# A change to a kernel

A Trainium2 kernel in raw Bass. Each change is traced through the code before it is run; then its result is given, and at the end why.

## The inputs

From the reference program:

~~~python
D_MODEL = 1024
BATCH = 1
SEQ = 512
DEPTH = 2
MLA_HEADS = 8
MLA_Q_LORA = 256
MLA_KV_LORA = 128
MLA_NOPE = 64
MLA_ROPE = 32
MLA_V = 64
SWA_HEADS = 8
SWA_KV_HEADS = 2
SWA_HEAD_DIM = 64
SWA_WINDOW = 128
SB_HEADS = 8
SB_HEAD_DIM = 64
D_FF = 4 * D_MODEL
BLOCK = 128
ROPE_THETA = 10000.0
EPS = 1e-6
N_BRANCHES = 3
MIX_A = MLA_HEADS * MLA_V
MIX_B = SWA_HEADS * SWA_HEAD_DIM
MIX_C = SB_HEADS * SB_HEAD_DIM
SPLIT_SIZES = (
    MLA_Q_LORA, MLA_KV_LORA, MLA_ROPE,
    SWA_HEADS * SWA_HEAD_DIM, SWA_KV_HEADS * SWA_HEAD_DIM, SWA_KV_HEADS * SWA_HEAD_DIM,
    SB_HEADS * SB_HEAD_DIM, SB_HEADS * SB_HEAD_DIM, SB_HEADS * SB_HEAD_DIM,
    N_BRANCHES * D_MODEL,
)
IN_WIDTH = sum(SPLIT_SIZES)
SPLIT_POINTS = [int(v) for v in np.cumsum(SPLIT_SIZES)[:-1]]
kernel_name = "hybrid_mla_swa_sinks_stickbreak_gated"
_drawn_inputs = setup_inputs
def setup_inputs(seed: int = 0) -> dict:
    key = jax.random.key(seed)
    ks = jax.random.split(key, 24)
    f32 = jnp.float32
    def dense(k, fan_in, fan_out):
        return jax.random.normal(k, (DEPTH, fan_in, fan_out), f32) * fan_in ** -0.5
    def gain(k, n):
        return 1.0 + 0.05 * jax.random.normal(k, (DEPTH, n), f32)
    x = jax.random.normal(ks[0], (BATCH, SEQ, D_MODEL), f32)
    start = jax.random.randint(ks[1], (BATCH, 1), 0, 1024, dtype=jnp.int32)
    positions = start + jnp.arange(SEQ, dtype=jnp.int32)[None, :]
    return {
        "x": x,
        "positions": positions,
        "g_mix_pre": gain(ks[2], D_MODEL),
        "w_in": dense(ks[3], D_MODEL, IN_WIDTH),
        "b_gate": 0.02 * jax.random.normal(ks[4], (DEPTH, N_BRANCHES * D_MODEL), f32),
        "g_q_lat": gain(ks[5], MLA_Q_LORA),
        "g_kv_lat": gain(ks[6], MLA_KV_LORA),
        "w_uq": dense(ks[7], MLA_Q_LORA, MLA_HEADS * (MLA_NOPE + MLA_ROPE)),
        "w_ukv": dense(ks[8], MLA_KV_LORA, MLA_HEADS * (MLA_NOPE + MLA_V)),
        "swa_sinks": 0.5 * jax.random.normal(ks[9], (DEPTH, SWA_HEADS), f32),
        "w_o_mla": dense(ks[10], MIX_A, D_MODEL),
        "w_o_swa": dense(ks[11], MIX_B, D_MODEL),
        "w_o_sb": dense(ks[12], MIX_C, D_MODEL),
        "w_out": dense(ks[13], D_MODEL, D_MODEL),
        "g_mix_post": gain(ks[14], D_MODEL),
        "g_mlp_pre": gain(ks[15], D_MODEL),
        "w_up": dense(ks[16], D_MODEL, D_FF),
        "w_down": dense(ks[17], D_FF, D_MODEL),
        "g_mlp_post": gain(ks[18], D_MODEL),
    }
def setup_inputs(seed=0):
    import zlib
    import numpy as np
    out = dict(_drawn_inputs(seed))
    spreads = {}
    factors = {'b_gate': 7.508, 'g_q_lat': 5.988, 'g_kv_lat': 3.084, 'swa_sinks': 7.632}
    for name, (base, spread) in spreads.items():
        noise = np.random.default_rng([zlib.crc32(name.encode()), seed]).standard_normal(out[name].shape)
        drawn = base * np.exp(spread * noise) if base else spread * noise
        out[name] = __import__('jax').numpy.asarray(drawn.astype(out[name].dtype))
    for name, factor in factors.items():
        out[name] = (out[name] * factor).astype(out[name].dtype)
    return out
~~~

## The kernel

This version passes the check below. Parts that the changes do not touch are left out, as marked.

~~~python
from contextlib import ExitStack
import concourse.bass as bass
import numpy as np
from concourse import mybir
ALU = mybir.AluOpType
ACT = mybir.ActivationFunctionType
F32 = mybir.dt.float32
F32R = mybir.dt.float32r
I32 = mybir.dt.int32
P = 128
DEPTH, D, SEQ = 2, 1024, 512
HEADS, HEAD = 8, 64
ROPE_DIM, Q_LORA, KV_LORA = 32, 256, 128
D_FF = 4096
# ... lines 15 to 18 left out
KT = D // P
NB = SEQ // P
PAIRS = HEADS // 2
CH = KT * P
GROUPS = D_FF // D
RING = 4
HALF = 5
ALL, HALF_A, HALF_B = slice(0, SEQ), slice(0, SEQ // 2), slice(SEQ // 2, SEQ)
HALVES = (HALF_A, HALF_B)
def order():
# ... lines 29 to 47 left out
    for p in range(PAIRS):
        more = p + 1 < PAIRS
# ... lines 50 to 57 left out
    def halved(*name):
        return [e for t in range(HALF) for e in own(*name, t)] \
            + [((*name, t, h), (*name, t)) for h in range(2) for t in range(HALF, KT)]
    seq += halved("out")
    seq += [e for t in range(KT) for e in own("up", 0, t)]
    for g in range(GROUPS):
        if g + 1 < GROUPS:
            seq += [e for t in range(KT) for e in own("up", g + 1, t)]
        seq += [e for t in range(KT) for e in own("down", g, t)] if g + 1 < GROUPS else halved("down", g)
    return seq
ORDER = order()
T = {tile: k for k, (tile, _) in enumerate(ORDER)}
TILES = len(T)
C = {}
for _, _chunk in ORDER:
    if _chunk and _chunk not in C:
# ... lines 74 to 80 stand in the diff
WIDTH = [4 * P if name == ("mla_v",) else (3 - name[1] % 2) * P if name[0] == "mla" else CH for name in C]
OUT_CHUNKS = [C["out", t] for t in range(KT)]
SIDE = [("latent", 2), ("up", 0, 2)]
FIRST = [(0, 1), (1, 2), (2, 4), (4, 8)]
APART = [("mla_k", 0)] + [("mla_v", j) for j in range(NB - 1)]
G = {tile: k for k, tile in enumerate(tile for tile in T if tile not in SIDE + APART)}
V_PRE, V_GATE, V_Q, V_KV, V_POST, V_MPRE, V_MPOST, V_SINK = 0, 8, 32, 34, 35, 43, 51, 59
# ... lines 88 to 104 left out
CAUSAL_COLS, BANDED_COLS = 1280, 896
POST, MPRE, MPOST = range(3)
SQUARES = 2 * KT - HALF
SQUARED_AT = (0, SQUARES, SQUARES + KT)
SUMMED_AT = (0, SQUARES - 2, SQUARES - 2 + KT - 1)
SUM_OF = {(POST, 0): 3, (POST, 1): 4, (MPRE, 0): 5, (MPOST, 0): 6, (MPOST, 1): 7}
# ... lines 111 to 114 left out
        self.sem, self.per, self.now = sem, per, now
    def __call__(self, n):
        return self.sem, self.per * self.now[0] + n
def trunk(nc, A_x, A_pos, A_w, A_vec, A_const, A_trig, A_first, out):
    x_spill = nc.dram_tensor("x_spill", (P, KT, SEQ), F32).ap()
    now = [0]
    with ExitStack() as ctx:
# ... lines 122 to 143 left out
        def vec(i, rows=slice(0, P), layer=None):
            col = (now[0] if layer is None else layer) * VECS + i
            return vec_all[rows, col:col + 1]
# ... lines 147 to 216 left out
        sq = place("sq", [P, 2, SEQ], F32, r3)
# ... lines 218 to 220 left out
        rstd = place("rstd", [P, SEQ], F32, r3 + 12288)
        rsq = place("rsq", [P, SEQ], F32, r3 + 14336)
        hf = place("hf", [P, 3, SEQ], F32, r3 + 16384)
# ... lines 224 to 241 left out
        STICK_COLS = (512, 512, 256)
        vec_loaded, angles_loaded, const_loaded = sem("vec_loaded"), sem("angles_loaded"), sem("const_loaded")
        x_loaded = [sem(f"x_loaded{t}") for t in range(KT)]
# ... lines 245 to 249 left out
        stored = sem("stored")
# ... lines 251 to 255 left out
        def signal(name, per):
            return Signal(sem(name), per, now)
        whi = signal("w_hi_ready", CHUNKS)
        wlo = signal("w_lo_ready", CHUNKS)
        full = signal("tile_full", TILES)
# ... lines 261 to 265 left out
        squared = signal("squared", 2 * SQUARES + KT)
        summed = signal("summed", 2 * (SQUARES - 2) + KT - 1)
        sum_all = signal("sum_all", 8)
        rs_guess = signal("rs_guess", 16)
        rs_square = signal("rs_square", 8)
        rs_step = signal("rs_step", 16)
        hf_set = signal("latent_scaled", 3)
        lat_h = signal("latent_hi_ready", 3)
# ... lines 274 to 281 stand in the diff
        kr_sum = signal("kr_sum", 1)
        kr_hi = signal("kr_hi", 2)
        kr_lo = signal("kr_lo", 2)
        mq_f = signal("mla_q_f", 8)
# ... lines 286 to 351 left out
        def cols_of(t, h):
            return HALVES[h] if t >= HALF else ALL
# ... lines 354 to 364 left out
        def tile_bank(name):
            return (proj + [side_bank])[slot(name)[0]]
# ... lines 367 to 372 left out
        def freed(name):
            b, n = slot(name)
            return (free + [side_free.sem])[b], n + 1
        def free_of(name):
            return freed(name)[0]
# ... lines 378 to 400 left out
        with nc.Block() as block:
            @block.sync
            def _(sp):
                sp.dma_start(vec_all[:, :], A_vec).then_inc(vec_loaded, 16)
                for t in range(KT):
                    sp.dma_start(x[:, t, :], A_x[:, t, :]).then_inc(x_loaded[t], 16)
                for gc in range(3, DEPTH * CHUNKS):
                    c = gc % CHUNKS
# ... lines 409 to 416 stand in the diff
                        sp.wait_ge(*full(LAST[gone % CHUNKS] + 1))
                    now[0] = gc // CHUNKS
                    if c in OUT_CHUNKS:
                        t = OUT_CHUNKS.index(c)
                        if t == 0:
                            sp.wait_ge(*full(T["o", 1, KT - 1] + 1))
                            if now[0]:
                                sp.wait_ge(spilled, 16 * KT * now[0])
                        sp.dma_start(x[:, t, :], (x_spill if now[0] else A_x)[:, t, :]).then_inc(x_loaded[t], 16)
# ... lines 426 to 438 stand in the diff
                    n = len(pairs)
                    for i, ((a, al), (b, bl)) in enumerate(pairs):
                        for j, (s, m) in enumerate(((a, b), (a, bl), (al, b))):
                            mm = pe.matmul(o, s, m, start=start and i == 0 and j == 0,
                                           stop=last and i == n - 1 and j == 2, skip_group_check=True)
                    return mm
                def add(o, stationary, moving):
                    return pe.matmul(o, stationary, moving, start=False, stop=True, skip_group_check=True)
                def column_sums(to, parts):
                    for i, part in enumerate(parts):
# ... lines 449 to 454 left out
                def norm_sum(j, h=0):
                    e, cols = square_of(j, KT - 1, h)
                    pe.wait_ge(*summed(SUMMED_AT[j] + gathered(e - 1)))
                    pe.matmul(sum_bank(h)[:, cols], cst[:, ONE, :].bitcast(F32), acc[:, cols], start=True, stop=False)
                    pe.wait_ge(*squared(SQUARED_AT[j] + e + 1))
# ... lines 460 to 465 left out
                def take_bank(name):
                    if slot(name)[1]:
                        pe.wait_ge(free_of(name), slot(name)[1])
                def weight(c, i):
# ... lines 470 to 472 left out
                    gc, rows = now[0] * CHUNKS + c, slice(i * P, (i + 1) * P)
                    return (chunk_in(gc, w_hi, side_hi)[:, rows], chunk_in(gc, w_lo, side_lo)[:, rows])
                def tile(name, hi, lo, ready=None, halfway=None, cols=ALL):
                    c = chunk_of(name)
                    pe.wait_ge(*wlo(c + 1))
                    take_bank(name)
# ... lines 479 to 485 stand in the diff
                    mm.then_inc(full.sem, 1)
                def halved(name, hi, lo, j, ready=None):
                    for t, h, one in tiles_of(*name):
                        tile(one, hi, lo, ready if t == 0 else None,
                             (lambda: norm_sum(j)) if (t, h) == (HALF, 1) else None, cols_of(t, h))
                def three_halves(names, ready, j):
                    def piece(name, t, h):
                        cols = HALVES[h]
                        return three(tile_bank(name)[:, cols],
                                     [(weight(C[name], t), (h_hi[:, t, cols], h_lo[:, t, cols]))],
# ... lines 496 to 499 left out
                    for h in range(2):
                        for t in range(KT):
                            pe.wait_ge(*hlo(ready + KT * h + t + 1))
                            for name in names:
                                mm = piece(name, t, h)
                                if h and t == KT - 1:
                                    mm.then_inc(full.sem, 1)
# ... lines 507 to 511 left out
                def three_tiles(names):
                    for t in range(KT):
# ... lines 514 to 516 left out
                        for name in names:
                            mm = three(tile_bank(name)[:, :], [(weight(C[name], t), (h_hi[:, t, :], h_lo[:, t, :]))],
                                       start=t == 0, last=t == KT - 1)
                            if t == KT - 1:
                                mm.then_inc(full.sem, 1)
                def turn(name, of_name, src):
                    pe.wait_ge(*freed(of_name))
# ... lines 524 to 528 left out
                    mm.then_inc(full.sem, 1)
                def out_tile(b, t):
# ... lines 531 to 533 left out
                    three(tile_bank(name)[:, :], [(weight(c, 4 * (t % 2) + q), (o_hi[b % 2][:, q, :], o_lo[b % 2][:, q, :]))
                                                  for q in range(PAIRS)]).then_inc(full.sem, 1)
# ... lines 536 to 617 left out
                def band_scores(t):
                    pe.wait_ge(*rpo_l(t + 2))
                    pe.wait_ge(*p_exp(banks_of(HEADS + 2 * t)))
                    for n, (j, q0, w, b, col) in enumerate(BANDED):
# ... lines 622 to 627 left out
                        if n % 2:
                            both = cst[:, MASK_CAUSAL:MASK_PREV + 1, :].rearrange("p a c -> p (a c)")
# ... lines 630 to 688 left out
                def up(g):
# ... lines 690 to 694 left out
                        tile(("up", g, t), h_hi, h_lo)
                def down(g):
# ... lines 697 to 700 left out
                        tile(("down", g, t), u_hi[g % 2], u_lo[g % 2], (u_l, KT * g) if t == 0 else None)
# ... lines 702 to 705 left out
                for now[0] in range(DEPTH):
# ... lines 707 to 709 left out
                        three_tiles([("latent", i) for i in range(3)])
                    tile(("latent", 3), h_hi, h_lo, None, x_square_sum)
# ... lines 712 to 767 left out
                    for p in range(PAIRS):
                        more = p + 1 < PAIRS
# ... lines 770 to 817 left out
            def _(act):
                LN_EXP = "natural_log_exp_and_others"
                def split(c):
                    gc = now[0] * CHUNKS + c
                    if gc >= DEPTH * CHUNKS:
                        return
                    act.wait_ge(*landed(gc))
                    w = WIDTH[c % CHUNKS]
                    act.activation(chunk_in(gc, w_hi, side_hi)[:, 0:w], chunk_in(gc, raw, side_raw)[:, 0:w], ACT.Copy)\
                       .then_inc(whi.sem, 1)
                def table_sin(n, to, i, rows):
                    act.wait_ge(angle_set, n)
                    act.activation(to[rows, :], tab[rows, i, :], ACT.Sin, scale=trig[rows, 4 * i + 3:4 * i + 4])\
                       .then_inc(setup_act, 1)
                def square(j, t, src, h=0):
                    e, cols = square_of(j, t, h)
                    if e == 0 and (j or now[0]):
                        act.wait_ge(*summed(SUMMED_AT[j]))
                        act.wait_ge(*sum_all(SUMS_PRIOR[j]))
                    elif e == KT + 1:
# ... lines 838 to 844 stand in the diff
                    act.activation(to, to, ACT.Exp, scale=-0.5).then_inc(rs_guess.sem, 1)
                    if square is not None:
                        act.wait_ge(*rs_guess(n + 2))
                        act.activation(square, to, ACT.Square).then_inc(rs_square.sem, 1)
                def norm_guess(j, h=0):
                    n, cols = SUM_OF[j, h], ALL if j == MPRE else HALVES[h]
                    act.wait_ge(*sum_all(n + 1))
                    guess(2 * n, rs0[:, cols], sum_bank(h)[:, cols], 0.0, 1.0 / D)
                def tile_ready(name):
                    act.wait_ge(*full(T[name] + 1))
                def next_in(t, gain, cols=ALL):
                    act.activation(h_hi[:, t, cols], x[:, t, cols], ACT.Copy, scale=gain)\
                       .then_inc(hhi.sem, 2 if cols is ALL else 1)
                def x_square(t):
                    act.activation(xsq[:, t, :], x[:, t, :], ACT.Square).then_inc(x_sq.sem, 1)
                def soft_out(n):
                    to, rows = dn[0:HEAD, :], slice(HEAD, P)
                    if n < HEADS:
# ... lines 863 to 865 left out
                        src = pv_bank[rows, :]
                    else:
                        act.wait_ge(*den(n - HEADS + 1))
                        src = dn[rows, :]
                    if n > 0:
                        act.wait_ge(*pv_free(n))
                    act.activation(to, src, ACT.Ln).then_inc(den_inv.sem, 1)
                    act.wait_ge(*den_inv(2 * n + 1))
                    act.activation(to, to, ACT.Exp, scale=-1.0).then_inc(den_inv.sem, 1)
                def band_hi(n):
                    soft_hi(HEADS + n, bs_f[n % 2][:, :], bp_hi[:, :])
                def sink_exp(n):
# ... lines 878 to 880 left out
                    act.activation(dn[HEAD:P, :], bmxr[n % 2][HEAD:P, :].bitcast(F32), ACT.Exp, scale=-1.0,
                                   bias=vec(V_SINK + head, slice(HEAD, P))).then_inc(sink_e.sem, 1)
                def out_hi(n):
                    b, q = n // 2 // PAIRS, n // 2 % PAIRS
                    act.wait_ge(*pv_free(n + 1))
                    act.activation(o_hi[b][:, q, :], of[:, :], ACT.Copy).then_inc(o_h.sem, 1)
                def soft_exp(n):
                    if n < HEADS:
                        to, banks, widths, scale = s_f, score, STICK_COLS, float((HEAD + ROPE_DIM) ** -0.5)
                    else:
                        to, banks, widths, scale = bs_f[n % 2], band[n % 2], (SEQ, BANDED_COLS - SEQ), 1.0
# ... lines 892 to 924 left out
                def stick_in(p, i):
                    name = ("stick", p, i)
                    if i < 2:
# ... lines 928 to 930 left out
                        src = tmp[:, :]
# ... lines 932 to 946 left out
                def stick_hi(h):
# ... lines 948 to 950 left out
                    act.activation(sp_hi[:, :], fb[h % 2][:, :], ACT.Copy).then_inc(sp_h.sem, 1)
                def stick_probs(h):
                    act.wait_ge(*sp_l(h + 1))
                    for b, w in enumerate(STICK_COLS):
                        act.wait_ge(*tail_full(3 * h + b + 1))
                        src, off = stick[h % 2][b]
                        act.activation(fb[h % 2][:, b * SEQ:b * SEQ + w], src[:, off:off + w], ACT.Exp)\
                           .then_inc(a_exp.sem, 1)
                def stick_probs_hi(h):
                    act.wait_ge(*a_exp(3 * h + 3))
                    act.wait_ge(*pv_full(2 * HEADS + h))
                    act.activation(p_hi[:, :], fb[h % 2][:, :], ACT.Copy).then_inc(p_h.sem, 1)
                def stick_part(h):
# ... lines 964 to 966 left out
                    act.activation(ra[HEAD * (h % 2):HEAD * (h % 2 + 1), :], pv_bank[0:HEAD, :], ACT.Copy)                       .then_inc(sbo_part.sem, 1)
                def stick_out(p):
                    act.wait_ge(*sbo(2 * p + 2))
                    act.activation(o_hi[0][:, p, :], ra[:, :], ACT.Copy).then_inc(sbo_h.sem, 1)
                def gate_soft(t):
                    to = mix[:, t, :]
                    act.wait_ge(*freed(("gate", 0, t)))
                    act.activation(to, to, ACT.Exp, scale=-1.0, bias=less_b(t)).then_inc(gate_step.sem, 1)
# ... lines 975 to 977 left out
                    act.activation(to, to, ACT.Exp, scale=-1.0).then_inc(mix_gate.sem, 1)
                def gate_sigmoid(b, t, to):
                    act.wait_ge(*freed(("gate", b, t)))
                    return act.activation(to, to, ACT.Sigmoid, bias=vec(V_GATE + b * KT + t))
                def mix_high(t):
                    act.wait_ge(*mix_add(KT + t + 1))
                    act.activation(mix_hi[:, t, :], mix[:, t, :], ACT.Copy).then_inc(mix_h.sem, 1)
                def up(g):
                    for t in range(KT):
                        name, n = ("up", g, t), KT * g + t
                        if n > 1:
                            split(C[name] + 2)
                        if g == 1 and t == 4:
                            norm_guess(MPRE)
                        if g < GROUPS - 1:
                            tile_ready(name)
                            if n > 1:
                                act.wait_ge(*u_s(n - 1))
                                act.wait_ge(*u_h(n - 1))
                            act.activation(relu[:, n % 2, :], tile_bank(name)[:, :], ACT.Relu).then_inc(free_of(name), 1)
# ... lines 998 to 1004 stand in the diff
                def out_part(t, h):
# ... lines 1006 to 1017 stand in the diff
                now[0] = 0
                for i, (a, b) in enumerate(FIRST):
                    act.dma_start(first(raw, i), A_first[:, 3 * P * a:3 * P * b])\
                       .then_inc(first_loaded[i], 16)
                    if i == 1:
                        act.dma_start(pos_i[:, :], A_pos.broadcast_to([P, SEQ])).then_inc(angles_loaded, 16)
# ... lines 1024 to 1026 left out
                for t in range(KT):
                    act.wait_ge(x_loaded[t], 16)
                    next_in(t, vec(V_PRE + t, layer=0))
# ... lines 1030 to 1044 left out
                act.activation(tri01[:, :], cst_f[:, TRI01 * P:(TRI01 + 1) * P], ACT.Copy).then_inc(const_set, 1)
# ... lines 1046 to 1048 left out
                for now[0] in range(DEPTH):
                    for i in range(3):
                        tile_ready(("latent", i))
                        act.activation(cf[:, i, :], tile_bank(("latent", i))[:, :], ACT.Copy)\
                           .then_inc(free_of(("latent", i)), 1)
                    for i in range(3):
                        act.wait_ge(*freed(("latent", i)))
                        act.activation(csq[:, i, :], cf[:, i, :], ACT.Square).then_inc(c_sq.sem, 1)
# ... lines 1057 to 1066 left out
                    for i, to in enumerate((cqn_hi[:, 0, :], cqn_hi[:, 1, :], ckn_hi[:, :])):
                        act.wait_ge(*hf_set(i + 1))
                        act.activation(to, hf[:, i, :], ACT.Copy).then_inc(lat_h.sem, 1)
# ... lines 1070 to 1147 left out
                    for p in range(PAIRS):
                        h, more = 2 * p, p + 1 < PAIRS
# ... lines 1150 to 1202 left out
                        if t % 2:
                            split(C["o", 2, t // 2] + 2)
                            mix_high(t - 3)
                            mix_high(t - 2)
                    mix_high(KT - 2)
# ... lines 1208 to 1235 stand in the diff
                    up(0)
                    for g in range(GROUPS - 1):
# ... lines 1238 to 1247 stand in the diff
                    if now[0] + 1 == DEPTH:
                        down_part(HALF + 1, 1)
                        down_part(HALF + 2, 1)
# ... lines 1251 to 1266 stand in the diff
                            if t == 3:
                                split(CHUNKS + 3)
            @block.vector
            def _(dve):
                steps = [0]
# ... lines 1272 to 1279 left out
                def angle_turns(i):
                    step(dve.tensor_scalar(ang, pos_f, trig_col(i, 0), None, ALU.mult))
                    step(dve.tensor_scalar(turns, ang, 1.0 / TWO_PI, 12582912.0, ALU.mult, ALU.add))
# ... lines 1283 to 1298 left out
                def split(c):
                    gc = now[0] * CHUNKS + c
                    if gc >= DEPTH * CHUNKS:
                        return
                    dve.wait_ge(*whi(c + 1))
                    w = WIDTH[c % CHUNKS]
                    dve.tensor_tensor(chunk_in(gc, w_lo, side_lo)[:, 0:w], chunk_in(gc, raw, side_raw)[:, 0:w],
                                      chunk_in(gc, w_hi, side_hi)[:, 0:w].bitcast(F32), ALU.subtract).then_inc(wlo.sem, 1)
                def gather(j, t, h=0):
                    e, cols = square_of(j, t, h)
                    if t in (0, KT - 1):
                        return
                    dve.wait_ge(*squared(SQUARED_AT[j] + e + 1))
                    if t == 1:
                        if j or now[0]:
                            dve.wait_ge(*sum_all(SUMS_PRIOR[j]))
                        dve.scalar_tensor_tensor(out=acc[:, :], in0=sq[:, 0, :], scalar=EPS_ROW, in1=sq[:, 1, :],
                                                 op0=ALU.add, op1=ALU.add).then_inc(summed.sem, 2)
                    else:
                        dve.wait_ge(*summed(SUMMED_AT[j] + gathered(e - 1)))
                        dve.tensor_tensor(acc[:, cols], acc[:, cols], sq[:, e % 2, cols], ALU.add).then_inc(summed.sem, 1)
                def newton(n, total, count, start, t, to):
                    dve.scalar_tensor_tensor(out=t, in0=t, scalar=-0.5 / count, in1=total,
                                             op0=ALU.mult, op1=ALU.mult).then_inc(rs_step.sem, 1)
                    dve.wait_ge(*rs_step(2 * n + 1))
                    dve.scalar_tensor_tensor(out=to, in0=t, scalar=1.5, in1=start,
                                             op0=ALU.add, op1=ALU.mult).then_inc(rs_step.sem, 1)
                    dve.wait_ge(*rs_step(2 * n + 2))
                def norm_refine(j, h=0):
                    n, cols = SUM_OF[j, h], ALL if j == MPRE else HALVES[h]
                    dve.wait_ge(*rs_guess(2 * n + 2))
                    dve.tensor_tensor(rst[:, cols], rs0[:, cols], rs0[:, cols], ALU.mult).then_inc(rs_square.sem, 1)
                    dve.wait_ge(*rs_square(n + 1))
                    newton(n, sum_bank(h)[:, cols], D, rs0[:, cols], rst[:, cols], rstd[:, cols])
                def next_lo(t, n, gain, cols=ALL):
                    dve.wait_ge(*hhi(n))
# ... lines 1335 to 1357 stand in the diff
                    tile_ready(name)
                    if scale == 1.0:
                        ins = dve.tensor_tensor(to, tile_bank(name)[:, :], rstd_x[:, :], ALU.mult)
                    else:
                        ins = dve.scalar_tensor_tensor(out=to, in0=tile_bank(name)[:, :], scalar=scale, in1=rstd_x[:, :],
                                                       op0=ALU.mult, op1=ALU.mult)
                    ins.then_inc(free_of(name), 1)
                def probs_lo(n, src, hi, lo):
                    dve.wait_ge(*p_h(n + 1))
                    dve.tensor_tensor(lo, src, hi.bitcast(F32), ALU.subtract).then_inc(p_l.sem, 1)
                def biggest(n, order, banks, to, floor=None):
                    m = 4 * n
                    banded = order is not CAUSAL
# ... lines 1371 to 1373 left out
                    for i, (j, q0, w, b, col) in enumerate(order):
# ... lines 1375 to 1380 left out
                        src = banks[b][:, col:col + w]
# ... lines 1382 to 1402 left out
                def mla_q(h):
# ... lines 1404 to 1407 left out
                    dve.tensor_tensor(mqf[:, :], tile_bank(name)[:, :], QPE, ALU.mult).then_inc(mq_f.sem, 1)
                    dve.wait_ge(*mq_f(h + 1))
                    dve.sem_inc(free_of(name), 1)
# ... lines 1411 to 1487 left out
                def stick_min(h):
                    for b, w in enumerate(STICK_COLS):
# ... lines 1490 to 1494 left out
                        src, off = stick[h % 2][b]
                        dve.tensor_scalar(fb[h % 2][:, b * SEQ:b * SEQ + w], src[:, off:off + w], 40.0, None, ALU.min)\
                           .then_inc(z_min.sem, 1)
                def stick_max(h):
                    dve.wait_ge(*z_ln(h + 1))
                    for b, w in enumerate(STICK_COLS):
                        src, off = stick[h % 2][b]
# ... lines 1502 to 1534 left out
                def up(g):
# ... lines 1536 to 1559 left out
                def down(g):
# ... lines 1561 to 1574 left out
                def down_part(t, h):
                    g = GROUPS - 1
                    name, cols = (("down", g, t, h) if t >= HALF else ("down", g, t)), cols_of(t, h)
# ... lines 1578 to 1617 left out
                for now[0] in range(DEPTH):
# ... lines 1619 to 1646 left out
                    tile_ready(("latent", 3))
                    kr_bank = tile_bank(("latent", 3))
                    dve.tensor_tensor(tmp[:, :], tab[:, 3, :], rstd_x[:, :], ALU.mult).then_inc(kr_part.sem, 1)
                    dve.wait_ge(*kr_part(1))
                    dve.tensor_tensor(rb[:, :], kr_bank[:, :], tmp[:, :], ALU.mult).then_inc(free_of(("latent", 3)), 1)
# ... lines 1652 to 1765 left out
                    for p in range(PAIRS):
                        h, more = 2 * p, p + 1 < PAIRS
# ... lines 1768 to 1837 left out
                        gated(2, t + 1)
                        if t:
                            mix_low(t - 2)
                            mix_low(t - 1)
# ... lines 1842 to 1866 stand in the diff
                        up(g + 1)
# ... lines 1868 to 1894 stand in the diff
                def band_maximum(n):
                    pool.wait_ge(*mx_step(4 * n + 4))
                    if n > HEADS + 1:
                        pool.wait_ge(*shift(banks_of(n - 1)))
# ... lines 1899 to 1902 left out
                def mix_in(b, t):
                    pool.wait_ge(*freed(("o", b, t)))
                    if b == 1:
                        pool.wait_ge(*freed(("o", 0, t)))
                    else:
                        pool.wait_ge(*mix_add(t + 1))
                    pool.tensor_tensor(mix[:, t, :], mix[:, t, :], gated_at(b, t), ALU.add).then_inc(mix_add.sem, 1)
                for now[0] in range(DEPTH):
# ... lines 1911 to 1927 left out
                    for h in range(HEADS):
# ... lines 1929 to 1933 left out
                        for off in (0, 512, 896, 1024):
                            to = fb[h % 2][:, off:off + P]
                            pool.tensor_tensor(to, to, tri01[:, :], ALU.mult).then_inc(z_mask.sem, 1)
# ... lines 1937 to 1940 left out
def constants():
# ... lines 1942 to 1949 left out
    full, part = inv(HEAD)[row % (HEAD // 2)], inv(ROPE_DIM)[row % (ROPE_DIM // 2)]
# ... lines 1951 to 1957 left out
    cols = [v for f, ph, s in trig for v in (f, ph * 2 * np.pi, zero, s)]
    return const, np.stack(cols, axis=1).astype(np.float32)
# ... lines 1960 to 1962 left out
def weight_stream(w_in, w_uq, w_ukv, w_o, w_out, w_up, w_down):
# ... lines 1964 to 1966 left out
    both = [np.concatenate([64 * t + r(64), 64 * (t + 4) + r(64)]) for t in range(PAIRS)]
# ... lines 1968 to 2028 left out
~~~

## The check

Each version is built for the chip and then run in the instruction-level simulator with its race detector on. The run must end, and the outputs must be finite and agree with the reference within bounds. A version can fail by a data race, a semaphore race, a deadlock, NaN or inf, wrong values, a read of memory that it has not written, or a refusal by the build. The simulator fills memory that was never written with NaN and refuses most reads of bytes that still belong to an earlier tile.

## Change 1, to the kernel above

~~~diff
--- before.py
+++ after.py
@@ -74,7 +74,7 @@
         C[_chunk] = len(C)
 CHUNKS = len(C)
 LAST = [max(T[tile] for tile, chunk in ORDER if chunk and C[chunk] == c) for c in range(CHUNKS)]
-SIDE_CHUNKS = [l * CHUNKS + C[name] for l in range(DEPTH) for name in (("latent", 1), ("latent", 2), ("up", 0, 1), ("up", 0, 2))
+SIDE_CHUNKS = [l * CHUNKS + C[name] for l in range(DEPTH) for name in (("latent", 0), ("latent", 1), ("up", 0, 0), ("up", 0, 1))
                if l or name[0] == "up"]
 IN_RING = [gc for gc in range(DEPTH * CHUNKS) if gc not in SIDE_CHUNKS]
 RING_AT = {gc: n for n, gc in enumerate(IN_RING)}
@@ -274,8 +274,8 @@
         lat_l = signal("latent_lo_ready", 3)
         hhi = signal("h_hi_ready", 32)
         hlo = signal("h_lo_ready", 32)
-        scaled_y = signal("scaled_y", 32)
-        res = signal("residual", 32)
+        scaled_y = signal("scaled_y", 16)
+        res = signal("residual", 16)
         rsq_set = signal("rsq_set", 1)
         y_rsq = signal("y_rsq", 8)
         kr_part = signal("kr_part", 1)
@@ -409,8 +409,8 @@
                     if gc == RING:
                         sp.dma_start(cst_f[:, :], A_const).then_inc(const_loaded, 16)
                     if gc in SIDE_CHUNKS:
-                        now[0] = gc // CHUNKS - (c < C["up", 0, 1])
-                        sp.wait_ge(*full(T[("o", 2, KT - 1) if c >= C["up", 0, 1] else ("down", GROUPS - 2, KT - 1)] + 1))
+                        now[0] = gc // CHUNKS - (c < C["up", 0, 0])
+                        sp.wait_ge(*full(T[("o", 2, KT - 1) if c >= C["up", 0, 0] else ("down", GROUPS - 2, KT - 1)] + 1))
                     elif gc >= RING:
                         gone = IN_RING[RING_AT[gc] - RING]
                         now[0] = gone // CHUNKS
@@ -426,13 +426,11 @@
                     sp.dma_start(chunk_in(gc, raw, side_raw)[:, 0:WIDTH[c]], A_w[gc // CHUNKS, c][:, 0:WIDTH[c]])\
                       .then_inc(landed(gc)[0], 16)
                 now[0] = DEPTH - 1
-                for t in range(KT):
-                    sp.wait_ge(*res(2 * KT + t + 1))
-                    sp.dma_start(out[:, t, HALF_A], x[:, t, HALF_A]).then_inc(stored, 16)
-                for t in range(KT):
-                    sp.wait_ge(*res(3 * KT + t + 1))
-                    sp.dma_start(out[:, t, HALF_B], x[:, t, HALF_B]).then_inc(stored, 16)
-                sp.wait_ge(stored, 2 * 16 * KT)
+                for h, cols in enumerate(HALVES):
+                    for t in range(0, KT, 2):
+                        sp.wait_ge(*res((2 + h) * KT // 2 + t // 2 + 1))
+                        sp.dma_start(out[:, t:t + 2, cols], x[:, t:t + 2, cols]).then_inc(stored, 16)
+                sp.wait_ge(stored, 16 * KT)
             @block.tensor
             def _(pe):
                 def three(o, pairs, start=True, last=True, mm=None):
@@ -479,7 +477,7 @@
                     for t in range(KT):
                         if ready:
                             pe.wait_ge(*ready[0](ready[1] + t + 1))
-                        if halfway and t == KT // 2:
+                        if halfway and t == (KT // 2 if cols is ALL else KT // 2 + 1):
                             halfway()
                         mm = three(tile_bank(name)[:, cols], [(weight(c, t), (hi[:, t, cols], lo[:, t, cols]))],
                                    start=t == 0, last=t == KT - 1)
@@ -838,7 +836,7 @@
                         act.wait_ge(*sum_all(SUM_OF[j, 0] + 1))
                     elif e > 1:
                         act.wait_ge(*summed(SUMMED_AT[j] + gathered(max(1, e - 2))))
-                    act.activation(sq[:, e % 2, cols], src[:, t, cols], ACT.Square).then_inc(squared.sem, 1)
+                    act.activation(sq[:, e % 2, cols], src[:, cols], ACT.Square).then_inc(squared.sem, 1)
                 def guess(n, to, src, bias, scale, square=None):
                     act.activation(to, src, ACT.Ln, bias=bias, scale=scale).then_inc(rs_guess.sem, 1)
                     act.wait_ge(*rs_guess(n + 1))
@@ -998,7 +996,7 @@
                         act.wait_ge(*freed(name))
                         act.activation(u_hi[g % 2][:, t, :], relu[:, n % 2, :], ACT.Square).then_inc(u_h.sem, 1)
                         if g == 0:
-                            square(MPRE, t, x)
+                            square(MPRE, t, x[:, t, :])
                 def down(g):
                     for t in range(KT):
                         split(C["down", g, t] + 2)
@@ -1006,12 +1004,14 @@
                     name = ("out", t, h) if t >= HALF else ("out", t)
                     cols = cols_of(t, h)
                     tile_ready(name)
-                    act.activation(y[:, t, cols], tile_bank(name)[:, cols], ACT.Copy).then_inc(free_of(name), 1)
-                    act.wait_ge(*freed(name))
-                    square(POST, t, y, h)
+                    square(POST, t, tile_bank(name), h)
+                    act.activation(y[:, t, cols], tile_bank(name)[:, cols], ACT.Copy, scale=vec(V_POST + t))\
+                       .then_inc(free_of(name), 1)
                 def down_part(t, h):
                     act.wait_ge(*freed(("down", GROUPS - 1, t, h) if t >= HALF else ("down", GROUPS - 1, t)))
-                    square(MPOST, t, y, h)
+                    cols = cols_of(t, h)
+                    square(MPOST, t, y[:, t, :], h)
+                    act.activation(y[:, t, cols], y[:, t, cols], ACT.Copy, scale=vec(V_MPOST + t))
                 def first_high(i):
                     act.wait_ge(first_loaded[i], 16)
                     act.activation(first(w_hi, i), first(raw, i), ACT.Copy).then_inc(first_hi, 1)
@@ -1208,28 +1208,29 @@
                     mix_high(KT - 1)
                     act.preload_act_table_set(LN_EXP)
                     for t in range(KT):
-                        if t < KT - 1:
+                        if t < HALF:
                             split(C["out", t] + 2)
-                        if t >= KT - 2:
-                            split(C["up", 0, 1] + 2 - KT + t)
+                        if t == HALF - 1:
+                            split(C["out", KT - 1])
+                        elif t == HALF:
+                            split(C["up", 0, 0])
+                            split(C["up", 0, 1])
+                        elif t == HALF + 1:
+                            split(C["up", 0, 2])
                         out_part(t, 0)
                     norm_guess(POST)
                     out_part(HALF, 1)
                     for t in range(KT):
-                        if t < 2:
-                            act.wait_ge(*res(t + 1))
-                            next_in(t, vec(V_MPRE + t), HALF_A)
-                            if t == 0:
-                                out_part(HALF + 1, 1)
-                            continue
-                        act.wait_ge(*res(t + 1))
+                        act.wait_ge(*res(t // 2 + 1))
                         next_in(t, vec(V_MPRE + t), HALF_A)
-                        if t == 2:
+                        if t == 0:
+                            out_part(HALF + 1, 1)
+                        elif t == 3:
                             out_part(HALF + 2, 1)
-                        elif t == 4:
+                        elif t == 5:
                             norm_guess(POST, 1)
                     for t in range(KT):
-                        act.wait_ge(*res(KT + t + 1))
+                        act.wait_ge(*res(KT // 2 + t // 2 + 1))
                         next_in(t, vec(V_MPRE + t), HALF_B)
                         if t == 3:
                             split(C["up", 0, 3])
@@ -1238,10 +1239,15 @@
                         up(g + 1)
                         down(g)
                     for t in range(KT):
-                        if t < KT - 1:
+                        if t < HALF:
                             split(C["down", GROUPS - 1, t] + 2)
-                        if t >= KT - 2:
-                            split(CHUNKS + 3 - KT + t)
+                        if t == HALF - 1:
+                            split(C["down", GROUPS - 1, KT - 1])
+                        elif t == HALF:
+                            split(CHUNKS + 0)
+                            split(CHUNKS + 1)
+                        elif t == HALF + 1:
+                            split(CHUNKS + 2)
                         down_part(t, 0)
                     norm_guess(MPOST)
                     down_part(HALF, 1)
@@ -1251,16 +1257,16 @@
                         norm_guess(MPOST, 1)
                     else:
                         for t in range(KT):
-                            act.wait_ge(*res(2 * KT + t + 1))
+                            act.wait_ge(*res(KT + t // 2 + 1))
                             next_in(t, vec(V_PRE + t, layer=now[0] + 1), HALF_A)
-                            if t == 0:
+                            if t == 1:
                                 down_part(HALF + 1, 1)
-                            elif t == 2:
+                            elif t == 3:
                                 down_part(HALF + 2, 1)
-                            elif t == 4:
+                            elif t == 5:
                                 norm_guess(MPOST, 1)
                         for t in range(KT):
-                            act.wait_ge(*res(3 * KT + t + 1))
+                            act.wait_ge(*res(3 * KT // 2 + t // 2 + 1))
                             next_in(t, vec(V_PRE + t, layer=now[0] + 1), HALF_B)
                             x_square(t)
                             act.dma_start(x_spill[:, t, :], x[:, t, :]).then_inc(spilled, 16)
@@ -1335,23 +1341,34 @@
                     dve.scalar_tensor_tensor(out=h_lo[:, t, cols], in0=x[:, t, cols], scalar=gain,
                                              in1=h_hi[:, t, cols].bitcast(F32), op0=ALU.mult,
                                              op1=ALU.subtract).then_inc(hlo.sem, 2 if cols is ALL else 1)
-                def residual(t, h, n0, gain, then):
-                    cols, n1 = HALVES[h], n0 + KT * h
-                    if t < KT:
-                        n = n1 + t
-                        if t > 2:
-                            dve.wait_ge(*res(n - 2))
-                        dve.scalar_tensor_tensor(out=hf[:, t % 3, cols], in0=y[:, t, cols], scalar=vec(gain + t),
-                                                 in1=rstd[:, cols], op0=ALU.mult, op1=ALU.mult).then_inc(scaled_y.sem, 1)
-                    if 1 <= t <= KT:
-                        n = n1 + t - 1
-                        dve.wait_ge(*scaled_y(n + 1))
+                def residual(p, h, n0, then):
+                    cols, n1, pairs = HALVES[h], n0 + KT // 2 * h, KT // 2
+                    def scaled_pair(q):
+                        if q > 1:
+                            dve.wait_ge(*res(n1 + q - 1))
+                        both = rstd[:, cols].unsqueeze(1).broadcast_to([P, 2, SEQ // 2])
+                        dve.tensor_tensor(hf[:, 0:2, HALVES[q % 2]], y[:, 2 * q:2 * q + 2, cols], both, ALU.mult)\
+                           .then_inc(scaled_y.sem, 1)
+                    def added_pair(q):
+                        dve.wait_ge(*scaled_y(n1 + q + 1))
                         if n0 == 0:
-                            dve.wait_ge(x_loaded[t - 1], 16 * (now[0] + 2))
-                        dve.tensor_tensor(x[:, t - 1, cols], x[:, t - 1, cols], hf[:, (t - 1) % 3, cols], ALU.add)\
-                           .then_inc(res.sem, 1)
-                    if t > 1 and then:
-                        then(t - 2, h)
+                            dve.wait_ge(x_loaded[2 * q], 16 * (now[0] + 2))
+                            dve.wait_ge(x_loaded[2 * q + 1], 16 * (now[0] + 2))
+                        to = x[:, 2 * q:2 * q + 2, cols]
+                        dve.tensor_tensor(to, to, hf[:, 0:2, HALVES[q % 2]], ALU.add).then_inc(res.sem, 1)
+                    if p == 0:
+                        scaled_pair(0)
+                        scaled_pair(1)
+                        added_pair(0)
+                        return
+                    if p < pairs:
+                        added_pair(p)
+                    if then:
+                        then(2 * p - 2, h)
+                    if p + 1 < pairs:
+                        scaled_pair(p + 1)
+                    if then:
+                        then(2 * p - 1, h)
                 def tile_ready(name):
                     dve.wait_ge(*full(T[name] + 1))
                 def scaled(name, to, scale=1.0):
@@ -1842,25 +1859,30 @@
                     mix_low(KT - 2)
                     mix_low(KT - 1)
                     for t in range(KT):
-                        if t < KT - 1:
+                        if t < HALF:
                             split(C["out", t] + 2)
-                        if t >= KT - 2:
-                            split(C["up", 0, 1] + 2 - KT + t)
+                        if t == HALF - 1:
+                            split(C["out", KT - 1])
+                        elif t == HALF:
+                            split(C["up", 0, 0])
+                            split(C["up", 0, 1])
+                        elif t == HALF + 1:
+                            split(C["up", 0, 2])
                         gather(POST, t)
                     norm_refine(POST)
                     def mlp_lo(t, h):
                         next_lo(t, (2 + h) * KT + t + 1, vec(V_MPRE + t), HALVES[h])
-                    for t in range(KT + 2):
-                        residual(t, 0, 0, V_POST, mlp_lo)
-                        if t == 0:
+                    for p in range(KT // 2 + 1):
+                        residual(p, 0, 0, mlp_lo)
+                        if p == 0:
                             gather(POST, HALF, 1)
-                        elif t == 3:
+                        elif p == 1:
                             gather(POST, HALF + 1, 1)
-                        elif t == 6:
+                        elif p == 3:
                             norm_refine(POST, 1)
-                    for t in range(KT + 2):
-                        residual(t, 1, 0, V_POST, mlp_lo)
-                        if t == 5:
+                    for p in range(KT // 2 + 1):
+                        residual(p, 1, 0, mlp_lo)
+                        if p == 2:
                             split(C["up", 0, 3])
                     up(0)
                     for g in range(GROUPS - 1):
@@ -1868,27 +1890,32 @@
                         down(g)
                     more = now[0] + 1 < DEPTH
                     for t in range(KT):
-                        if t < KT - 1:
+                        if t < HALF:
                             split(C["down", GROUPS - 1, t] + 2)
-                        if t >= KT - 2:
-                            split(CHUNKS + 3 - KT + t)
+                        if t == HALF - 1:
+                            split(C["down", GROUPS - 1, KT - 1])
+                        elif t == HALF:
+                            split(CHUNKS + 0)
+                            split(CHUNKS + 1)
+                        elif t == HALF + 1:
+                            split(CHUNKS + 2)
                         down_part(t, 0)
                     norm_refine(MPOST)
                     def layer_lo(t, h):
                         next_lo(t, (4 + h) * KT + t + 1, vec(V_PRE + t, layer=now[0] + 1), HALVES[h])
-                    for t in range(KT + 2):
-                        residual(t, 0, 2 * KT, V_MPOST, layer_lo if more else None)
-                        if t == 0:
+                    for p in range(KT // 2 + 1):
+                        residual(p, 0, KT, layer_lo if more else None)
+                        if p == 0:
                             down_part(HALF, 1)
-                        elif t == 2:
+                        elif p == 1:
                             down_part(HALF + 1, 1)
-                        elif t == 3:
+                        elif p == 2:
                             down_part(HALF + 2, 1)
-                        elif t == 6:
+                        elif p == 3:
                             norm_refine(MPOST, 1)
-                    for t in range(KT + 2):
-                        residual(t, 1, 2 * KT, V_MPOST, layer_lo if more else None)
-                        if t == 5 and more:
+                    for p in range(KT // 2 + 1):
+                        residual(p, 1, KT, layer_lo if more else None)
+                        if p == 2 and more:
                             split(CHUNKS + 3)
             @block.gpsimd
             def _(pool):
~~~

### Trace

1. The diff, in order.
 - `SIDE_CHUNKS` becomes chunks 0 and 1 of `latent` and of `up 0`; the SP side wait's threshold moves to `C["up", 0, 0]`.
 - `scaled_y` and `res` drop to 16 per layer.
 - The final stores become eight pair DMAs.
 - PE's `halfway` moves from t=4 to t=5 for half tiles.
 - `square` takes a 2-D source; `out_part` squares from PSUM, then copies with the gain; `down_part` squares `y`, then scales it in place with no increment.
 - ACT and DVE split earlier in the out and last down loops.
 - ACT waits on `res` by pair; its half-1 parts move.
 - DVE `residual` works on pairs through `hf[:, 0:2, ...]`.

2. Is the `res` numbering consistent? Added pairs give POST h0 1..4, h1 5..8; with `n0 = KT`, MPOST gives 9..12 and 13..16. ACT waits `res(t // 2 + 1)` = 1..4, `KT // 2 + ...` = 5..8, `KT + ...` = 9..12, `3 * KT // 2 + ...` = 13..16. SP waits `(2 + h) * KT // 2 + t // 2 + 1` = 9..12, 13..16. The total is 16 for both signals, matching `per`. Stores: 8 × 16 = 128 = `16 * KT`.

3. Is `hf` reused too soon? It is [P, 3, 512]; pair q uses slots 0:2, columns of `HALVES[q % 2]`. q=2 waits `res(n1 + 1)`, pair 0's add; q=3 waits `res(n1 + 2)`. At the first trip of h=1, pairs 0 and 1 overwrite what pairs 2 and 3 of h=0 read. With `then`, DVE has waited for `hhi` of t=7, which follows ACT's wait for the fourth add. In the last layer `then` is None, but these are write-after-read accesses on one VectorE; the adds are followed by `norm_refine`, with its waits, before the new writes. The Trainium skill's "VectorE: DVE Perf Modes" page states its same-engine danger for a read after a write; here the add does wait on `scaled_y` before reading.

4. Are the new operands legal? `rstd[:, cols]` is [128, 256], broadcast over a middle dimension to [128, 2, 256]; `y`, `hf` and `x` slices have that shape. Dim 0 remains the partition and the inner steps are element steps. The step-0 dimension is on an input only. Nothing printed shows `unsqueeze` elsewhere; it is an ordinary view. In `y` and `x`, each pair touches disjoint columns from those of the opposite half.

5. Does `x` arrive before a pair add? `added_pair` waits both `x_loaded[2q]` and `x_loaded[2q+1]` to `16 * (now[0] + 2)`. MPOST reuses the resident `x`, so no load wait is needed.

6. Could `out_part` free a bank under its reader? `square(POST, t, tile_bank(name), h)` comes first, then the Copy with `.then_inc(free_of(name), 1)`. ScalarE is strict FIFO, so the Copy's completion covers Square's read. The tile is ready through `tile_ready`, and both instructions read `[:, cols]`. The removed `freed` wait guarded Square's read of `y`, which no longer occurs. The bank is now held through square's waits: for e=9 it waits `sum_all` of half 0, which PE issues within tile ("out", 5, 1), before (6, 1). No cycle follows.

7. Does moving `halfway` to t=5 stall? In tile (5, 1), `norm_sum(0)` needs `squared` for e=7, from part (7, 0). That tile has been finished by PE, and ACT needs nothing from (5, 1) to square it. `latent 3` passes the default `ALL`, so it still fires at 4.

8. The in-place scale is the sharpest question: what publishes `y` to DVE? `act.activation(y[:, t, cols], y[:, t, cols], ACT.Copy, ...)` has no increment. ACT first waits for DVE's release of the tile; Square reads, then Copy rewrites after it on the same queue. For h=0, all t=0..7 are scaled before `norm_guess(MPOST)`, whose `rs_guess` increments come from later ACT instructions. DVE's `norm_refine` waits `rs_guess(2 * n + 2)` before `scaled_pair(0)`. For h=1, parts 5, 6, 7 precede `norm_guess(MPOST, 1)`, and its refine at p=3 precedes h=1. While DVE reads `y` in HALF_A, ACT writes HALF_B of t=5..7: disjoint. FIFO completion closes this provided a later instruction's increment covers an earlier one, as PE's untagged matmuls also rely on.

9. Are the values the same? The squares precede the gain in both places: raw PSUM in POST, raw `y` in MPOST. The gain enters exactly once, in ACT; `residual` multiplies only by `rstd`. The order of the two fp32 products, gain and then `rstd`, is as before.

10. Do the splits keep chunk order? Out: t=0..4 split out 2..6, t=4 adds out 7, t=5 up 0 and 1, t=6 up 2, later up 3. DVE is identical, so `whi` and `wlo` counts hold. Out 7 reuses out 3's ring slot, which needs tile out 3; ACT and DVE have finished parts through 3 by then. Up 2 reuses out 4's slot: ring order is out 4, 5, 6, 7, up 2. At t=6 that tile is complete. Up 3 waits for out 5 half 1, and its split remains in half 1. Last down: 2..7, then `CHUNKS + 0`, `+ 1`, `+ 2`, with chunk 2 in down 4's slot. Same result.

11. Is the side storage safe? The two DMAs of up 0 and 1 wait for `("o", 2, KT - 1)`, as the former side chunks did; the latent pair waits for the down tile of group 2. `now[0]` subtracts one exactly for latent. Layer 0's latent chunks stay in the ring for `FIRST`. How `chunk_in` picks a side slot and what those buffers alias are in left-out lines.

12. Can ACT and DVE lock in POST? DVE: scaled 0, 1, added 0, gather (5, 1), already squared. ACT: next_in 0, part (6, 1), next_in 1. DVE p=1: added 1, low 0, scaled 2, low 1, gather (6, 1). ACT: next_in 2, 3, part (7, 1), whose e=10 needs only gather (5, 1). DVE p=2: added 2, low 2, scaled 3, low 3. ACT: next_in 4, 5, guess. DVE p=3: added 3, lows 4, 5, refine. No cycle. PE's place for the second `norm_sum` is left out, but DVE now delivers more low tiles before refine than earlier.

13. In MPOST, ACT does next_in 0, 1, then needs DVE's part (6, 1), given after lows 0 and 1. Part (7, 1) follows lows 2 and 3 on DVE and next_in 3 on ACT. Guess comes after next_in 5, refine after low 5. This closes too. In the last layer, ACT runs parts 6 and 7 without `res` waits; DVE supplies them at p=1 and p=2.

14. No printed line yields a failure. The riskiest access is DVE's read of `y` after the untagged in-place Copy, closed by `dve.wait_ge(*rs_guess(2 * n + 2))` on a later ACT instruction. Residual doubt lies in side aliasing and the view call. The forecast is a pass.

Verdict before the run: it passes the check (chance of passing: 79 in 100).

### Result

The version passed the check.

## Why change 1 passed

A near version deadlocked:

~~~text
DeadlockException: Deadlock detected!
simulate(): machine quiescent with 6 timeline(s) still parked — deadlock:
  Core 0: DVE waits for ACT, ACT waits for DVE.
  Core 0: DVE is stuck at I-14890 (TensorScalarPtr, kernel.py:1341): h_hi_ready (Sem150) is 33 and must be >= 34. ACT I-11846 (Activation, kernel.py:854) would add 1, but comes 3 instructions after I-11842, where ACT is stuck; 30 more instructions would add to it.
[cut]
~~~

From that version to this one:

~~~diff
--- before.py
+++ after.py
@@ -1260,5 +1260,5 @@
                             act.wait_ge(*res(KT + t // 2 + 1))
                             next_in(t, vec(V_PRE + t, layer=now[0] + 1), HALF_A)
-                            if t == 0:
+                            if t == 1:
                                 down_part(HALF + 1, 1)
                             elif t == 3:
~~~

The easiest break is the order of ACT and DVE in the MPOST half-0 loop. DVE runs `down_part(HALF + 1, 1)` at `p == 1`, after `residual(1, ...)`, whose `then` calls are `next_lo` for t=0 and t=1. The call for t=1 waits `h_hi_ready` at (4 + 0) * 8 + 1 + 1 = 34. ACT's `next_in(0, ...)` raises it to 33 and `next_in(1, ...)` to 34. ACT's `down_part(HALF + 1, 1)` starts by waiting for DVE's release of that tile. The line `if t == 1:` puts it after `next_in(1, ...)`, so DVE gets its 34.

The near version had `if t == 0:`. ACT then entered the part with the count at 33. DVE sat in `next_lo` at I-14890: "is 33 and must be >= 34". The increment, I-11846, came 3 instructions after I-11842, where ACT was stuck, likely on `freed(...)`; the message does not name that wait.

The POST loop keeps `if t == 0:` safely: `out_part` reads the bank itself and, for e=9, waits for `sum_all`, not a DVE release. The rule, from the code and the message: before an in-order engine waits for the other's increment, it must issue what the other needs from it to reach that increment.

The trace in hindsight. The forecast was right. Step 13 decided it: next_in 0 and 1 on ACT, then DVE's part (6, 1), "given after lows 0 and 1"; recounted, that matches the 33 and 34 of the message. Step 14 ranked the untagged Copy of `y` as riskiest, while the near run broke at the place that step 13 had closed. The pass settles, for the checker, the doubts over the `unsqueeze` view, the side buffers' aliasing and the second `norm_sum`. Steps 11 and 12 rested partly on left-out lines. Step 8's claim that a later ACT increment covers the earlier Copy was accepted by the race detector; the pass settles nothing about the chip.

To carry over. When a loop on one of two in-order engines goes from single tiles to pairs, list for each interleaved side job how many of the other engine's signals are waited for before it, and check that the partner issues those first.
